# A change to a kernel

A Trainium2 kernel in Tile. Each change is traced through the code before it is run; then its result is given, and at the end why.

## The inputs

From the reference program:

~~~python
D_MODEL = 1024
BATCH = 1
SEQ = 512
DEPTH = 1
GRID_W = 64
CTX_LEN = 256
DN_HEADS = 4
DN_DK = 128
DN_DV = 128
DN_QK = DN_HEADS * DN_DK
DN_WIDTH = DN_HEADS * DN_DV
DN_CONV_DIM = 2 * DN_QK + DN_WIDTH
SHORT_CONV = 7
CHUNK = 64
CF_CH = 512
CF_K = 31
D_MIX = DN_WIDTH + CF_CH
OFF_Z = DN_CONV_DIM
OFF_BA = OFF_Z + DN_WIDTH
OFF_CF = OFF_BA + 4 * DN_HEADS
D_IN = OFF_CF + 2 * CF_CH
N_EXPERTS = 64
TOP_K = 6
N_GROUPS = 8
TOPK_GROUPS = 4
D_EXPERT = 256
D_SHARED = 256
ROUTED_SCALE = 2.5
MOE_BLOCK = 128
EPS = 1e-6
DEPTH_2 = 2
N_MIXERS = 2
N_RWKV = (DEPTH_2 + N_MIXERS - 1) // N_MIXERS
N_MLA = DEPTH_2 // N_MIXERS
NORM_EPS = 1e-6
RWKV_HEAD = 64
RWKV_HEADS = D_MODEL // RWKV_HEAD
DECAY_LORA = 64
ICLR_LORA = 64
GN_EPS = 64e-5
N_DIR = 2
MLA_HEADS = 16
QK_NOPE = 64
QK_ROPE = 32
V_HEAD = 64
Q_LORA = 384
KV_LORA = 256
MLA_GATE = MLA_HEADS * V_HEAD
MLA_IN = Q_LORA + KV_LORA + QK_ROPE + MLA_GATE
ROPE_THETA = 10000.0
Q_BLOCK = 128
_drawn_inputs = setup_inputs
def setup_inputs(seed=0):
    out = dict(first_inputs(seed))
    for name, value in second_inputs(seed + 1).items():
        if name != "x":
            out[name + "_2"] = value
    return out
def setup_inputs(seed=0):
    import zlib
    import numpy as np
    out = dict(_drawn_inputs(seed))
    spreads = {}
    factors = {'ctx': 3.147,
     'c_ctx': 4.871,
     'g_mix': 3.051,
     'dn_norm_g': 3.258,
     'cf_ln_g': 3.809,
     'cf_ln_b': 4.56,
     'g_final': 2.72,
     'norm_g_2': 3.564,
     'rwkv_w1_2': 8.0,
     'rwkv_w2_2': 8.0,
     'rwkv_a0_2': 8.0,
     'rwkv_k_k_2': 3.235,
     'rwkv_k_a_2': 3.672,
     'rwkv_lnx_g_2': 7.849,
     'rwkv_lnx_b_2': 8.0,
     'mla_q_norm_g_2': 8.0,
     'mla_w_qb_2': 3.534,
     'mla_kv_norm_g_2': 8.0}
    for name, (base, spread) in spreads.items():
        noise = np.random.default_rng([zlib.crc32(name.encode()), seed]).standard_normal(out[name].shape)
        drawn = base * np.exp(spread * noise) if base else spread * noise
        out[name] = jnp.asarray(drawn.astype(out[name].dtype))
    for name, factor in factors.items():
        out[name] = (out[name] * factor).astype(out[name].dtype)
    return out
~~~

## The kernel

This version passes the check below. Parts that the changes do not touch are left out, as marked.

~~~python
import bisect
from contextlib import ExitStack
import math
import numpy as np
import concourse.bass as bass
import concourse.tile as tile
from concourse import mybir
F32 = mybir.dt.float32
F32R = mybir.dt.float32r
BF = mybir.dt.bfloat16
I32 = mybir.dt.int32
AF = mybir.ActivationFunctionType
OP = mybir.AluOpType
AX = mybir.AxisListType
P = 128
D = 1024
KT = 8
SX = 512
SC = 256
ST = SX + SC
# ... lines 21 to 118 left out
class Plan:
# ... lines 120 to 125 left out
        self.bank = [pp.tile([P, 512], F32, name=f"bank{i}") for i in range(8)]
# ... lines 127 to 133 left out
        for key, real in (("PE", nc.tensor), ("DVE", nc.vector), ("ACT", nc.scalar), ("POOL", nc.gpsimd), ("SP", nc.sync)):
            setattr(self, {"PE": "tensor", "DVE": "vector", "ACT": "scalar", "POOL": "gpsimd", "SP": "sync"}[key], _Engine(self, key, real))
# ... lines 136 to 139 left out
        self.mode, self.pool_no, self.left, self.right, self.low = mode, 0, 0, SBCOLS, SBCOLS
        self.tile_no = self.seq = self.virt_no = 0
        self.psum_no = 0
        self.after = []
        self.reset()
    def reset(self):
# ... lines 146 to 149 left out
        self.cnt = np.zeros(cap, np.int32)
# ... lines 151 to 157 left out
    def tile_pool(self, name, bufs=1, space=None, side="left"):
        sp = {None: None, bass.MemoryType.PSUM: "PSUM", bass.MemoryType.DRAM: "DRAM"}[space]
        return _Pool(self, name, bufs, sp, side)
    def cells(self, ap):
# ... lines 162 to 165 left out
        if base >= 4 * self.nb + 4 * (VB // 512):
            c = np.array([ap.offset])
            for s, n in sorted(dims, key=lambda d: -abs(d[0])):
                c = np.unique((c[:, None] + s * (np.arange(n) if abs(s) >= 256 else np.unique(np.r_[np.arange(0, n, max(1, 256 // max(1, abs(s)))), n - 1]))).reshape(-1))
            return base + np.unique(c // 256)
        esz = 2 if ap.dtype == BF else 4
        row = dims[0][0]
# ... lines 173 to 177 left out
        for s, n in dims[1:]:
# ... lines 179 to 181 left out
            c = (c[:, None] + s * np.unique(np.r_[np.arange(0, n, k), n - 1])).reshape(-1)
        c = np.unique(c * esz // self.BUCKET)
        return (q[:, None] * self.nb + c).reshape(-1)
# ... lines 185 to 236 left out
        self.after = []
# ... lines 238 to 272 left out
            if m <= 32 and k.get("tile_position") is not None:
                c *= 0.3
            elif m <= 64 and (k.get("tile_position") is not None or int(l.shape[0]) <= 64):
# ... lines 276 to 432 left out
        p.mode = "direct"
# ... lines 434 to 440 left out
        p.mode = "rec"
# ... lines 442 to 457 left out
def _chan(a):
    a = np.asarray(a)
    n = a.shape[-1] // P
    a = a.reshape(-1, n, P)
    return np.ascontiguousarray(a.transpose(2, 0, 1).reshape(P, -1))
def _chan_taps(a):
    a = np.asarray(a)
    t, c = a.shape
    return np.ascontiguousarray(a.reshape(t, c // P, P).transpose(2, 1, 0).reshape(P, -1))
CST = {}
CSTN = [0, 0]
def _constants():
    parts = [[], []]
    grp = [0]
    def add(name, a):
        a = np.asarray(a, np.float32).reshape(P, -1)
# ... lines 474 to 494 left out
    add("glt", np.broadcast_to((g8[None, :] < g8[:, None]).reshape(1, 64), (P, 64)))
    e = np.arange(64)
    lt = np.zeros((P, 64))
# ... lines 498 to 516 left out
def _rope():
    t = np.arange(SX)
    inv = (1.0 / (np.float32(10000.0) ** (np.arange(0, 16, 2, dtype=np.float32) / np.float32(16)))).astype(np.float32)
    row, col = (t // 64).astype(np.float32), (t % 64).astype(np.float32)
    ang = np.concatenate([row[:, None] * inv, col[:, None] * inv], axis=-1).astype(np.float32).T
# ... lines 522 to 524 left out
    return np.concatenate([np.tile(c, (4, 1)), np.tile(s, (4, 1))], axis=1).astype(np.float32)
ROPE = _rope()
TBL0 = np.zeros((NSLOT, 2), np.float32)
TBL0[:, 0] = SX + np.arange(NSLOT) % 32
def host_layout(inp):
    g = {k: np.asarray(v) for k, v in inp.items()}
    o = {}
    o["xT"] = np.ascontiguousarray(g["x"][0].T.reshape(KT, P, SX).transpose(1, 0, 2))
    o["ctxT"] = np.ascontiguousarray(g["ctx"][0].T.reshape(KT, P, SC).transpose(1, 0, 2))
    o["ctx2T"] = np.ascontiguousarray(g["ctx_2"][0].T.reshape(KT, P, SC).transpose(1, 0, 2))
    vec = []
    for n in VEC:
# ... lines 537 to 541 left out
        elif n == "rwkv_r_k_2":
            a = _chan(a.reshape(1, D))
# ... lines 544 to 547 left out
    o["vec"] = np.ascontiguousarray(np.concatenate(vec, axis=1))
    o["cst"], o["cst2"] = CONSTS
    o["tbl0"] = TBL0
    o["zeros"] = np.zeros((SX + 32, D), np.float32)
    o["dnp"] = np.ascontiguousarray(np.concatenate(
        [g["dn_a_log"].reshape(-1), g["dn_dt_bias"].reshape(-1), g["router_bias"].reshape(-1)])[None, :])
    gu = np.concatenate([g["exp_w_gate"][0], g["exp_w_up"][0]], axis=2)
    o["exp_gu"] = np.ascontiguousarray(gu.reshape(64, KT, P, 512).transpose(0, 2, 1, 3).reshape(64, P, KT * 512))
    o["exp_dn"] = np.ascontiguousarray(g["exp_w_down"][0].reshape(64, 2, P, D).transpose(0, 2, 1, 3).reshape(64, P, 2 * D))
    for n in ("w_mod", "w_in", "w_out", "router_w", "sh_w_gate", "sh_w_up", "sh_w_down"):
        o[n] = np.ascontiguousarray(g[n][0])
    o["mod_w_2"] = np.ascontiguousarray(g["mod_w_2"])
    o["rwkv_w_in"] = np.ascontiguousarray(g["rwkv_w_in_2"][0])
    o["rwkv_w_out"] = np.ascontiguousarray(g["rwkv_w_out_2"][0])
    for n in ("w1", "a1"):
        o["rwkv_" + n] = np.ascontiguousarray(g[f"rwkv_{n}_2"][0].transpose(1, 0, 2).reshape(D, P))
    w2 = np.zeros((2, P, D), np.float32)
    w2[0, :64], w2[0, 64] = g["rwkv_w2_2"][0, 0], g["rwkv_w0_2"][0, 0]
    w2[1, 64:], w2[1, 0] = g["rwkv_w2_2"][0, 1], g["rwkv_w0_2"][0, 1]
    o["rwkv_w2"] = w2
    sw = np.r_[16:32, 0:16]
    mi = g["mla_w_in_2"][0]
    o["mla_w_in"] = np.ascontiguousarray(np.concatenate([mi[:, :672], mi[:, 640:672][:, sw], mi[:, 672:]], axis=1))
    qb = g["mla_w_qb_2"][0].reshape(384, 4, 4, 96)
    pe = qb[..., 64:]
    o["mla_w_qb"] = np.ascontiguousarray(np.concatenate(
        [qb[..., :64].reshape(384, 4, 256), pe.reshape(384, 4, 128), pe[..., sw].reshape(384, 4, 128)], axis=2).reshape(384, 2048))
    kvb = g["mla_w_kvb_2"][0].reshape(256, 16, 128)
    o["mla_w_kvb"] = np.ascontiguousarray(np.concatenate(
        [kvb[..., :64].reshape(256, 1024), kvb[..., 64:].reshape(256, 1024)], axis=1))
    o["mla_w_out"] = np.ascontiguousarray(g["mla_w_out_2"][0])
    o["rope"] = ROPE
    o["rwkv_a2"] = np.ascontiguousarray(g["rwkv_a2_2"][0].reshape(P, D))
    return o
def kpn(ap):
    return ap.rearrange("(k p) n -> p k n", p=P)
def inv32(tc, nc, pool, dpool, M, X, XT, U, nb, wid):
    Ms, Xs, XTs = ([a] if not isinstance(a, list) else a for a in (M, X, XT))
    L = len(Ms)
    n = L * U * nb
    assert n <= P
    scr = dpool.tile([n, 32, 32], F32, name="scrN", tag="scrN", bufs=2)
    scx = dpool.tile([2, n, 32, 32], F32, name="scrX", tag="scrX", bufs=2)
    sv = scr[:].rearrange("(l u b) i j -> l b i u j", b=nb, l=L)
    for l in range(L):
        nc.gpsimd.memset(Xs[l], 0.0)
        nc.gpsimd.memset(XTs[l], 0.0)
# ... lines 595 to 597 left out
    N = pool.tile([P, 32, 32], F32, name="fsN", tag="fsN")
    T = pool.tile([P, 32, 32], F32, name="fsT", tag="fsT")
    W = pool.tile([P, 256], F32, name="fsW", tag="fsW")
    nc.sync.dma_start(out=N[:n], in_=scr[:])
    Tf = T[:n].rearrange("p i j -> p (i j)")
    nc.gpsimd.memset(Tf, 0.0)
    nc.gpsimd.memset(Tf[:, 0:1024:33], 1.0)
    for m in range(31, 0, -1):
        c = 32 - m
        w_ = W[:n, 0:m * c].rearrange("p (m c) -> p m c", c=c)
        nc.vector.tensor_tensor(out=w_, in0=N[:n, 0:m, m:m + 1].to_broadcast([n, m, c]),
                                in1=T[:n, m:m + 1, m:32].to_broadcast([n, m, c]), op=OP.mult)
        nc.vector.tensor_tensor(out=T[:n, 0:m, m:32], in0=T[:n, 0:m, m:32], in1=w_, op=OP.subtract)
    nc.vector.tensor_copy(out=N[:n].rearrange("p i j -> p j i"), in_=T[:n])
    nc.sync.dma_start(out=scx[0], in_=T[:n])
# ... lines 613 to 635 left out
        for mode in ("size", "rec"):
# ... lines 637 to 640 left out
def _body(tc, nc, h, out, dbg, stop, es):
# ... lines 642 to 645 left out
    cpool = es.enter_context(tc.tile_pool(name="consts", bufs=1))
# ... lines 647 to 649 left out
    def ps(name):
        return psum.tile([P, 512], F32, name=name, tag="ps")
# ... lines 652 to 671 left out
    def mm(o, l, r, start=True, stop=True):
        nc.tensor.matmul(o, lhsT=l, rhs=r, start=start, stop=stop)
    modv = cpool.tile([P, 48, 2], F32, name="modv")
    modv2 = cpool.tile([P, 48, 2], F32, name="modv2")
    def silu_cols(names, name):
        sc = cpool.tile([P, KT, 32], F32, name=name)
        nc.gpsimd.memset(sc[:], 0.0)
        for r, n in enumerate(names):
            t = cpool.tile([P, KT], F32, name=f"{name}t{r}")
            nc.scalar.activation(out=t[:], in_=V(n), func=AF.Tanh, scale=0.5)
# ... lines 682 to 685 left out
    def weights(stack, bufs, cols, side="left"):
        old = dict(W)
# ... lines 688 to 695 left out
    def modulation(sc, wsrc, n0, n1, dst, bias, d0):
        for n in range(n0, n1):
# ... lines 698 to 710 left out
            nc.vector.tensor_tensor(out=dst[:, d0 + n * 4:d0 + n * 4 + 4, :],
                                    in0=pt[:, 0:8].rearrange("p (q r) -> p q r", r=2),
                                    in1=bias(n).unsqueeze(2).to_broadcast([P, 4, 2]), op=OP.add)
# ... lines 714 to 740 left out
    def bcast_rows(cols, n):
        pb = ps("pbc")
        for j in range(n):
            mm(pb[:, j * P:(j + 1) * P], cols[:, j:j + 1].to_broadcast([P, P]), ident)
        return pb
# ... lines 746 to 754 left out
    def norm_mod(pool, src, dst, N, l, r, name):
        offs = list(range(0, N, P))
        r_ = rms_cols(pool, [src(k) for k in range(KT)], offs, 1.0 / D, EPS, name)
        pb = bcast_rows(r_, len(offs))
        g_ = fma_cols(V("norm_g_2", l * 8, l * 8 + 8), modv2, l * 24 + 8, r, name + "g")
        for k in range(KT):
            nc.vector.scalar_tensor_tensor(out=dst(k), in0=src(k), scalar=g_[:, k:k + 1], in1=pb[:, :N], op0=OP.mult, op1=OP.mult)
            nc.scalar.activation(out=dst(k), in_=dst(k), func=AF.Identity, bias=modv2[:, l * 24 + k, r:r + 1])
# ... lines 763 to 765 left out
    ha0 = cpool.tile([P, 16], F32, name="ha0")
    nc.vector.tensor_scalar_mul(out=ha0[:], in0=V("rwkv_a0_2"), scalar1=0.5)
# ... lines 768 to 772 left out
    def head_rows(pool, src, N, name, mul, add, lo=None):
        n = N // P
        sq = pool.tile([P, N], F32, name=name, tag=name)
        nc.scalar.activation(out=sq[:], in_=src, func=AF.Square)
        pr = ps("phs")
        for j in range(n):
            mm(pr[:, 2 * j:2 * j + 2], sq[:, j * P:(j + 1) * P], SELH)
        x = pr[:, 0:2 * n]
        if lo is not None:
            t = cpool.tile([P, 64], F32, name="rsl", tag="rsl", bufs=2)[:, 0:2 * n]
            nc.vector.tensor_scalar(out=t, in0=x, scalar1=lo, scalar2=None, op0=OP.max)
            x = t
        r_ = rsqrt_(x, 2 * n, mul, add)
        pb = ps("phb")
        for j in range(n):
            for q in range(2):
                mm(pb[64 * q:64 * q + 64, j * P:(j + 1) * P], r_[:, 2 * j + q:2 * j + q + 1].to_broadcast([P, 64]), ident)
        return pb
    CFG_C = dict(wa=2, wb=1, wc=1024, lp=1, ST=2, BKT=2, ARB=2, M6=1, X6=1, XT6=1, VS=1, SV=1, rkk=2, kds=1, y=1, vg=1, bo=2, oy=1, per=1)
    CFG_X = dict(wa=4, wb=2, wc=1024, lp=2, a2c=2, ST=4, BKT=4, ARB=4, M6=2, X6=2, XT6=1, VS=2, SV=2, rkk=2, kds=2, y=2, vg=1, bo=2, oy=1, per=2)
    def rwkv(N, src, resid, r, Sin, S, last, side, cfg):
        NP = N // 256
        spill = dpool.tile([5, KT, P, N], F32, name=f"spill{N}")
        vsp = dpool.tile([N // P, P, D], F32, name=f"vsp{N}")
        sL = ExitStack()
        pl_ = sL.enter_context(tc.tile_pool(name="rwkvl", bufs=1, side=side))
        hidw = [pl_.tile([P, N], F32, name=f"hidw{d}") for d in range(2)]
        hida = pl_.tile([P, N], F32, name="hida")
        sA = ExitStack()
        weights(sA, cfg["wa"], 2048, side)
        pA_ = sA.enter_context(tc.tile_pool(name="rwkva", bufs=1, side=side))
        hp = pA_.tile([P, KT, N + 2], F32, name="hp")
        nc.gpsimd.memset(hp[:, :, 0:1], 0.0)
        nc.gpsimd.memset(hp[:, :, N + 1:N + 2], 0.0)
        norm_mod(pA_, src, lambda k: hp[:, k, 1:N + 1], N, 0, r, "n2")
# ... lines 808 to 811 left out
        def lerp(j):
            lp = pA_.tile([P, KT, N], F32, name="lp", tag="lp", bufs=cfg["lp"])
            for k in range(KT):
                nc.vector.scalar_tensor_tensor(out=lp[:, k], in0=xx[:, k], scalar=V("rwkv_mu_2", j * 8 + k), in1=hp[:, k, 1:N + 1],
                                               op0=OP.mult, op1=OP.add)
            return lp
        def stage():
            return pA_.tile([P, N], F32, name="stage", tag="stage", bufs=3)
        def proj(j, dst):
            lp = lerp(j)
            for m2 in range(4):
                w = wslot("rwin", nc.sync, rw_in[j][:, :, m2 * 256:(m2 + 1) * 256], KT, 256)
                for mi in range(2):
                    m = m2 * 2 + mi
                    pp_ = ps("prw")
                    for k in range(KT):
                        mm(pp_[:, :N], w[:, k, mi * P:(mi + 1) * P], lp[:, k], start=(k == 0), stop=(k == KT - 1))
                    dst(m, pp_[:, :N])
        for j, nm in ((4, "rwkv_w1"), (5, "rwkv_a1")):
            lp = lerp(j)
            w = wslot(nm, nc.sync, kpn(h[nm]), KT, P)
            ph_ = ps("plora")
            for k in range(KT):
                mm(ph_[:, :N], w[:, k, :], lp[:, k], start=(k == 0), stop=(k == KT - 1))
            if j == 4:
# ... lines 837 to 840 left out
                nc.scalar.activation(out=hidw[0][0:64], in_=ph_[0:64, :N], func=AF.Tanh)
                nc.scalar.activation(out=hidw[1][64:128], in_=ph_[64:128, :N], func=AF.Tanh)
            else:
                nc.scalar.copy(out=hida[:], in_=ph_[:, :N])
# ... lines 845 to 848 left out
        def kdst(m, p_):
# ... lines 850 to 854 left out
            pb = head_rows(pA_, kk[:], N, "ksq", 1.0, 0.0, 1e-24)
            nc.vector.tensor_tensor(out=kk[:], in0=kk[:], in1=pb[:, :N], op=OP.mult)
# ... lines 857 to 868 left out
        def gdst(m, p_):
            s_ = stage()
            nc.scalar.activation(out=s_[:], in_=p_, func=AF.Tanh, scale=0.5)
# ... lines 872 to 879 left out
        weights(sB, cfg["wb"], cfg["wc"], side)
        pw = sB.enter_context(tc.tile_pool(name="rwkvb", bufs=1, side=side))
        def T(shape, name, bufs=None):
            return pw.tile([P] + shape, F32, name=name, tag=name, bufs=bufs or cfg.get(name, 1))
        rkk, kds, ys, seen, st = {}, {}, {}, set(), {}
        vtk = vsp[:].rearrange("t p c -> (t p) c").rearrange("(c i) n -> i c n", i=64)
        def prep(ct, p, M):
            o = {}
            st[ct, p] = o
            if p == 0:
                rkk[ct] = T([3, N], "rkk")
                nc.sync.dma_start(out=rkk[ct][:], in_=spill[0:3, ct].rearrange("j p n -> p j n"))
                kds[ct] = T([N], "kds")
            w2c = T([2, P], "w2c")
            a2c = T([P], "a2c")
            nc.sync.dma_start(out=w2c[:], in_=h["rwkv_w2"].rearrange("d p n -> p d n")[:, :, ct * P:(ct + 1) * P])
            nc.sync.dma_start(out=a2c[:], in_=h["rwkv_a2"][:, ct * P:(ct + 1) * P])
            rng = [p * 256, (NP - 1 - p) * 256]
            o["rng"] = rng
            o["ST"] = T([2, 4, 2, P], "ST")
            o["BKT"] = T([2, 4, P], "BKT")
# ... lines 901 to 906 stand in the diff
                r_, k_, kk = rkk[ct][:, 0, tk], rkk[ct][:, 1, tk], rkk[ct][:, 2, tk]
                pz = ps("pz")
                for t in range(2):
                    mm(pz[:, t * P:(t + 1) * P], hidw[d][:, t0 + t * P:t0 + (t + 1) * P], w2c[:, d, :])
# ... lines 911 to 930 stand in the diff
                nc.vector.scalar_tensor_tensor(out=BK[:, :, 0, :], in0=c4(t1[:]), scalar=0.5, in1=c4(enL[:]), op0=OP.mult, op1=OP.mult)
# ... lines 932 to 938 stand in the diff
                else:
                    seen.add((ct, t0))
                    nc.gpsimd.tensor_tensor(out=kd, in0=th[:], in1=k_, op=OP.mult)
                nc.vector.tensor_tensor(out=BK[:, :, 1, :], in0=c4(kd), in1=c4(enL[:]), op=OP.mult)
                for q in range(2):
                    hl = slice(64 * q, 64 * q + 64)
                    nc.vector.scalar_tensor_tensor(out=o["ST"][hl, d, :, q, 0:64], in0=c4(kk[hl]), scalar=-1.0,
                                                   in1=eL[hl, :, exc:exc + 64], op0=OP.mult, op1=OP.mult)
                    nc.gpsimd.tensor_tensor(out=o["ST"][hl, d, :, q, 64:128], in0=c4(r_[hl]), in1=eL[hl, :, inc:inc + 64], op=OP.mult)
                pA, pB = ps("pA"), ps("pB")
                for c in range(4):
                    for q in range(2):
                        hl = slice(64 * q, 64 * q + 64)
                        ho = slice(64 - 64 * q, 128 - 64 * q)
                        st_, bk = o["ST"][hl, d, c, q, :], BK[hl, c]
# ... lines 954 to 961 left out
                nc.scalar.activation(out=M[:, d * 4:d * 4 + 4, :], in_=cv(pA[:])[:, :, 0:64], func=AF.Copy, scale=-1.0)
                nc.vector.tensor_tensor(out=o["ARB"][:, d], in0=cv(pA[:])[:, :, 64:128],
                                        in1=mk[:, 64:128].unsqueeze(1).to_broadcast([P, 4, 64]), op=OP.mult)
                for q in range(2):
                    ho = slice(64 - 64 * q, 128 - 64 * q)
                    nc.vector.tensor_tensor(out=o["ST"][ho, d, :, q, :], in0=cv(pB[:])[ho],
                                            in1=mk[ho].unsqueeze(1).to_broadcast([64, 4, P]), op=OP.mult)
                BKs = T([4, P], "BKs")
                nc.gpsimd.tensor_tensor(out=BKs[:], in0=BK[:].rearrange("p c a i -> p c (a i)"),
                                        in1=o["PC"][:, :, d:d + 1].to_broadcast([P, 4, P]), op=OP.mult)
                pt = ps("pbkt")
                for c in range(4):
                    nc.tensor.transpose(pt[:, c * P:(c + 1) * P], BKs[:, c, :], ident)
                nc.scalar.copy(out=o["BKT"][:, d], in_=cv(pt[:]))
        def level(ct, p, M, X, XT):
            pq = ps("pq6")
            for u in range(8):
# ... lines 979 to 986 stand in the diff
                for q in range(2):
                    hl = slice(64 * q, 64 * q + 64)
                    if u < 4:
                        mm(pd[hl, u * 64:(u + 1) * 64], QT[hl, u, :], X[hl, u, :])
                    else:
                        mm(pd[hl, u * 64:(u + 1) * 64], X[hl, u, :], QT[hl, u, :])
            pv = pd[:].rearrange("p (u i) -> p u i", u=8)
            nc.vector.tensor_tensor(out=X[:, 0:4], in0=X[:, 0:4], in1=pv[:, 0:4], op=OP.subtract)
            nc.vector.tensor_tensor(out=X[:, 4:8], in0=XT[:, 4:8], in1=pv[:, 4:8], op=OP.subtract)
            st[ct, p]["XF"] = X
        def scan_start(ct, p):
            o = st[ct, p]
            VS, SV = T([4, 2, 2, 64], "VS"), T([4, 2, 2, 64], "SV")
            o["VS"], o["SV"] = VS, SV
            cc = slice(ct * P, (ct + 1) * P)
            for d in range(2):
                c0 = o["rng"][d] // 64
                v = vtk[:, c0:c0 + 4, cc].rearrange("i c (q v) -> i c q v", q=2)
                nc.sync.dma_start(out=SV[64:128, :, d], in_=v)
                nc.sync.dma_start(out=VS[64:128, :, d, 0], in_=v[:, :, 0])
                nc.sync.dma_start(out=VS[0:64, :, d, 1], in_=v[:, :, 1])
                for q in range(2):
                    hl = slice(64 * q, 64 * q + 64)
                    src_, dst = S if p else Sin, VS[hl, 0 if d == 0 else 3, d, q]
# ... lines 1011 to 1014 left out
            o["py"] = ps("pyacc")
            tc.after = [o["XF"]]
            nc.tensor.matmul(o["py"][:, :N], lhsT=zb[:, 0:P], rhs=zb[:, 0:N], start=True, stop=False)
        def scan_step(ct, p, s_):
            o = st[ct, p]
            VS, SV, ST, XF, py = o["VS"], o["SV"], o["ST"], o["XF"], o["py"]
            cs = [s_, 3 - s_]
            px = ps("pX")
            for d in range(2):
                for q in range(2):
                    hl = slice(64 * q, 64 * q + 64)
                    mm(px[hl, d * 64:(d + 1) * 64], ST[:, d, cs[d], q, 0:64], VS[:, cs[d], d, q, :])
            xs = T([2, 64], "xs", 2)
            nc.scalar.copy(out=xs[:], in_=px[:, 0:P].rearrange("p (d v) -> p d v", d=2))
            pa = px[:, P:2 * P]
            for d in range(2):
                for q in range(2):
                    hl = slice(64 * q, 64 * q + 64)
                    mm(pa[hl, d * 64:(d + 1) * 64], XF[hl, d * 4 + cs[d], :], xs[hl, d, :])
            pav = pa.rearrange("p (d v) -> p d v", d=2)
            so = T([2, 64], "so", 2)
            for d in range(2):
                nc.scalar.copy(out=SV[0:64, cs[d], d, 0], in_=pav[0:64, d])
# ... lines 1038 to 1049 stand in the diff
                        dst = VS[hl, cs[d] + 1 - 2 * d, d, q] if s_ < 3 else S[hl, ct, d]
                        nc.vector.scalar_tensor_tensor(out=dst, in0=VS[hl, cs[d], d, q], scalar=o["PC"][hl, cs[d], d:d + 1],
                                                       in1=pSv[hl, d], op0=OP.mult, op1=OP.add)
            for d in range(2):
                c0 = o["rng"][d] + cs[d] * 64
                for q in range(2):
                    hl = slice(64 * q, 64 * q + 64)
                    mm(py[hl, c0:c0 + 64], VS[:, cs[d], d, q, :], ST[:, d, cs[d], q, 64:128], start=False, stop=False)
                    sa = SV[0:64, cs[d], d, 0, :] if q == 0 else so[64:128, d, :]
                    mm(py[hl, c0:c0 + 64], sa, o["ARB"][hl, d, cs[d], :], start=False, stop=False)
        def scan_end(ct, p):
            py = st[ct, p]["py"]
            nc.tensor.matmul(py[:, :N], lhsT=zb[:, 0:P], rhs=zb[:, 0:N], start=False, stop=True)
            if p == 0:
                ys[ct] = T([N], "y")
                nc.scalar.copy(out=ys[ct][:], in_=py[:, :N])
            else:
                nc.vector.tensor_tensor(out=ys[ct][:], in0=ys[ct][:], in1=py[:, :N], op=OP.add)
        oy, bos = {}, {}
        def bonus(ct):
            bo = T([N], "bo")
# ... lines 1071 to 1077 stand in the diff
        def readout(ct):
            y = ys[ct][:]
# ... lines 1080 to 1086 stand in the diff
            oy[ct // 4] = o_
            nc.vector.scalar_tensor_tensor(out=o_[:, ct % 4], in0=y, scalar=0.5, in1=vg[:], op0=OP.mult, op1=OP.mult)
        def w_out(a):
            n = W["cols"] // 4 // P
            for m2 in range(KT // n):
                w = wslot("rwo", nc.sync, rw_out[:, 4 * a:4 * a + 4, m2 * n * P:(m2 + 1) * n * P], 4, n * P)
                for mi in range(n):
                    m = m2 * n + mi
                    po = ps("prwo")
                    for k in range(4):
                        mm(po[:, :N], w[:, k, mi * P:(mi + 1) * P], oy[a][:, k], start=(k == 0), stop=(k == 3))
                    nc.vector.scalar_tensor_tensor(out=resid(m), in0=po[:, :N], scalar=modv2[:, 16 + m, r:r + 1], in1=resid(m),
                                                   op0=OP.mult, op1=OP.add)
        per = cfg["per"]
        for c0 in range(0, KT, per):
            cts = range(c0, c0 + per)
            for p in range(NP):
                M, X, XT = (T([per, 8, 64], n) for n in ("M6", "X6", "XT6"))
                for i, ct in enumerate(cts):
                    prep(ct, p, M[:, i])
                    if p == NP - 1:
                        bonus(ct)
                inv32(tc, nc, pw, dpool, *(a[:].rearrange("p l u i -> p (l u) i") for a in (M, X, XT)), 8 * per, 4, 64)
                for i, ct in enumerate(cts):
                    level(ct, p, M[:, i], X[:, i], XT[:, i])
# ... lines 1112 to 1130 left out
    def ctx_part():
        with ExitStack() as s3:
# ... lines 1133 to 1140 left out
            pi = s3.enter_context(tc.tile_pool(name="mlac", bufs=1, side="right"))
# ... lines 1142 to 1164 left out
    for _ in range(0 if skip1 else 1):
      with ExitStack() as s1:
# ... lines 1167 to 1170 left out
        pz2 = sq_.enter_context(tc.tile_pool(name="p0z", bufs=2))
# ... lines 1172 to 1178 left out
        xinv = bcast_rows(rms_cols(p1, [hx[:, k, :] for k in range(KT)], [0, P, 2 * P, 3 * P], 1.0 / D, EPS, "rx"), 4)
        cinv = bcast_rows(rms_cols(p1, [hc[:, k, :] for k in range(KT)], [0, P], 1.0 / D, EPS, "rc"), 2)
        gx = fma_cols(V("g_mix"), modv, 8, 0, "gx")
        gc_ = fma_cols(V("g_mix"), modv, 8, 1, "gcx")
        for k in range(KT):
            nc.vector.scalar_tensor_tensor(out=hx[:, k, :], in0=hx[:, k, :], scalar=gx[:, k:k + 1], in1=xinv[:],
                                           op0=OP.mult, op1=OP.mult)
            nc.scalar.activation(out=hx[:, k, :], in_=hx[:, k, :], func=AF.Identity, bias=modv[:, k, 0:1])
            nc.vector.scalar_tensor_tensor(out=hc[:, k, :], in0=hc[:, k, :], scalar=gc_[:, k:k + 1], in1=cinv[:, :SC],
                                           op0=OP.mult, op1=OP.mult)
            nc.scalar.activation(out=hc[:, k, :], in_=hc[:, k, :], func=AF.Identity, bias=modv[:, k, 1:2])
# ... lines 1190 to 1192 left out
        NT = SX + 3 + SC
# ... lines 1194 to 1211 left out
        nc.scalar.activation(out=nea[:], in_=dnp[:, 0:8], func=AF.Exp)
        for t in range(6):
            nc.scalar.activation(out=beta[:, t], in_=bav[:, t, :, 0], func=AF.Tanh, scale=0.5)
# ... lines 1215 to 1218 left out
        nc.scalar.activation(out=sp1[:], in_=sp1[:], func=AF.Exp, scale=-1.0)
        nc.scalar.activation(out=sp1[:], in_=sp1[:], func=AF.Ln, bias=1.0)
# ... lines 1221 to 1231 left out
        nc.scalar.activation(out=negc[:], in_=gcol[:], func=AF.Exp)
# ... lines 1233 to 1239 left out
        wip = ph.enter_context(tc.tile_pool(name="wip", bufs=1))
        def qkv_head(hd):
            for kind in (1, 0, 2):
# ... lines 1243 to 1245 left out
                px = ps("px")
                for k in range(KT):
                    mm(px[:], w[:, k, :], hx[:, k, :], start=(k == 0), stop=(k == KT - 1))
# ... lines 1249 to 1251 left out
                nc.scalar.copy(out=raw[:, 3:515], in_=px[:])
# ... lines 1253 to 1270 left out
                th = wip.tile([P, NT], F32, name="th", tag="th")
                nc.scalar.activation(out=th[:, :n], in_=acc, func=AF.Tanh, scale=0.5)
                nc.vector.scalar_tensor_tensor(out=acc, in0=th[:, :n], scalar=1.0, in1=acc, op0=OP.add, op1=OP.mult)
                if kind < 2:
# ... lines 1275 to 1277 left out
                    pb = bcast_rows(r_, 4)
                    nc.vector.tensor_tensor(out=acc[:, :SX], in0=acc[:, :SX], in1=pb[:], op=OP.mult)
                    if kind:
                        pb = bcast_rows(r_[:, 4:6], 2)
                        nc.vector.tensor_tensor(out=acc[:, SX + 3:], in0=acc[:, SX + 3:], in1=pb[:, :SC], op=OP.mult)
                if kind:
                    dst, sc_ = (ktok, 1.0) if kind == 1 else (vtok, 0.5)
                    for t0, nt in ((0, 4), (4, 2)):
# ... lines 1286 to 1288 left out
                        nc.scalar.activation(out=dst[:, hd, t0:t0 + nt], in_=pt[:, :nt * P].rearrange("p (h c) -> p h c", h=nt),
                                             func=AF.Copy, scale=sc_)
# ... lines 1291 to 1296 left out
        def z_head(hd):
            w = load_win(1536 + hd * P, P)
            pz = ps("pz")
            for k in range(KT):
                mm(pz[:], w[:, k, :], hx[:, k, :], start=(k == 0), stop=(k == KT - 1))
            th = pz2.tile([P, SX], F32, name="zt", tag="zt")
            nc.scalar.activation(out=th[:], in_=pz[:], func=AF.Tanh, scale=0.5)
            nc.vector.scalar_tensor_tensor(out=zs[:, hd, :], in0=th[:], scalar=1.0, in1=pz[:], op0=OP.add, op1=OP.mult)
        def cf_tile(i):
            wa = load_win(2064 + i * P, P)
            wb = load_win(2576 + i * P, P)
            pa, pb = ps("pa"), ps("pb")
            for k in range(KT):
                mm(pb[:], wb[:, k, :], hx[:, k, :], start=(k == 0), stop=(k == KT - 1))
            for k in range(KT):
                mm(pa[:], wa[:, k, :], hx[:, k, :], start=(k == 0), stop=(k == KT - 1))
            th = pz2.tile([P, SX], F32, name="zt", tag="zt")
            nc.scalar.activation(out=th[:], in_=pb[:], func=AF.Tanh, scale=0.5)
            cy = pz2.tile([P, SX], F32, name="cy", tag="cy")
            nc.vector.scalar_tensor_tensor(out=cy[:], in0=th[:], scalar=1.0, in1=pa[:], op0=OP.add, op1=OP.mult)
# ... lines 1317 to 1334 left out
        dl = ph.enter_context(tc.tile_pool(name="delta", bufs=1))
        S0 = {}
        egl = {}
        MM, XX, XTT, AT, QD = {}, {}, {}, {}, {}
        def delta_prep(hd):
            M = dl.tile([P, 12, P], F32, name="M", tag="M")
            A = dl.tile([P, 4, 2, P], F32, name="A", tag="A", bufs=2)
            Q = dl.tile([P, 4, 2, P], F32, name="Q", tag="Q", bufs=2)
            MM[hd], AT[hd], QD[hd] = M, A, Q
            gls = p0.tile([P, 6, 2], F32, name="gl", tag="gl", bufs=4)
            kds_ = p0.tile([P, 6, 2], F32, name="kd", tag="kd", bufs=4)
            for t in range(6):
# ... lines 1347 to 1355 left out
                nc.scalar.activation(out=eg[:], in_=pr, func=AF.Exp)
# ... lines 1357 to 1362 left out
                nc.scalar.activation(out=kd, in_=kd, func=AF.Exp)
# ... lines 1364 to 1373 left out
                nc.scalar.activation(out=dec[:, 0], in_=dec[:, 0], func=AF.Exp)
                nc.scalar.activation(out=dec[:, 1], in_=dec[:, 1], func=AF.Exp, scale=-1.0)
                if t < 4:
                    nc.scalar.activation(out=dec[:, 2], in_=dec[:, 2], func=AF.Exp)
                    nc.vector.tensor_tensor(out=A[:, t], in0=dec[:, 0:3:2],
                                            in1=pk[:, P:2 * P].unsqueeze(1).to_broadcast([P, 2, P]), op=OP.mult)
                for d in range(2):
                    nc.vector.scalar_tensor_tensor(out=M[:, t * 2 + d, :], in0=pk[:, 0:P], scalar=beta[:, t, d, hd:hd + 1],
                                                   in1=dec[:, d], op0=OP.mult, op1=OP.mult)
        def delta_inv(hd):
            M = MM[hd]
            X = dl.tile([P, 12, P], F32, name="X", tag="X", bufs=2)
            XT = dl.tile([P, 12, P], F32, name="XT", tag="XT")
            inv32(tc, nc, dl, dpool, M[:], X[:], XT[:], 12, 4, P)
            for s in (32, 64):
                for t in range(3):
                    pq = ps("pq")
                    for u in range(4):
                        mm(pq[:, u * P:(u + 1) * P], M[:, t * 4 + u, :], XT[:, t * 4 + u, :])
                    q = dl.tile([P, 4, P], F32, name="QT", tag="QT")
                    nc.vector.tensor_tensor(out=q[:], in0=pq[:].rearrange("p (u i) -> p u i", u=4),
# ... lines 1395 to 1415 left out
        def delta_scan(hd):
            X, A, Q = XX[hd], AT[hd], QD[hd]
            order = {0: [4, 5, 0, 1, 2, 3], 1: [5, 4, 3, 2, 1, 0]}
            S = {0: None, 1: None}
            for st in range(6):
                for d in range(2):
# ... lines 1422 to 1429 left out
                    px = ps("pks")
                    if S[d] is not None:
                        mm(px[:, 0:P], kT[:, hd, tcol(t):tcol(t) + P], S[d][:])
                        sc_ = negc[:, t, 0, hd:hd + 1] if d == 0 else nbegc[:, t, hd:hd + 1]
                        nc.vector.scalar_tensor_tensor(out=y[:], in0=px[:, 0:P], scalar=sc_, in1=v, op0=OP.mult, op1=OP.add)
                        v = y[:]
                    pv = px[:, P:2 * P]
                    mm(pv, X[:, t * 2 + d, :], v)
                    if st < 5:
                        v2 = dl.tile([P, P], F32, name="v2", tag=f"v2{d}")
                        nc.scalar.activation(out=v2[:], in_=pv, func=AF.Copy, scale=kd[:, d:d + 1])
                    if t < 4:
                        vn = dl.tile([P, P], F32, name="vn", tag=f"vn{d}")
                        if d == 0:
                            nc.scalar.activation(out=vn[:], in_=pv, func=AF.Copy, scale=beta[:, t, 0, hd:hd + 1])
# ... lines 1445 to 1455 left out
                    if st < 5:
                        pS = ps("pS")
                        mm(pS[:, 0:P], ktok[:, hd, t, :], v2[:])
                        Sn = dl.tile([P, P], F32, name="S", tag=f"S{d}", bufs=2)
                        if S[d] is None:
                            nc.vector.tensor_copy(out=Sn[:], in_=pS[:, 0:P])
                        else:
                            nc.vector.scalar_tensor_tensor(out=Sn[:], in0=S[d][:], scalar=gl[:, d:d + 1], in1=pS[:, 0:P],
# ... lines 1464 to 1482 left out
        p3 = s1.enter_context(tc.tile_pool(name="p3", bufs=1))
        for hd in range(4):
            r_ = rms_cols(p3, [oT[:, hd, :]], [0, P, 2 * P, 3 * P], 4.0 / P, 4 * EPS, "on")
            pb = bcast_rows(r_, 4)
            nc.vector.tensor_tensor(out=oT[:, hd, :], in0=oT[:, hd, :], in1=pb[:], op=OP.mult)
# ... lines 1488 to 1496 left out
        pb = bcast_rows(r_, 4)
        hlb = p3.tile([P, 4], F32, name="hlb")
        nc.vector.tensor_scalar_mul(out=hlb[:], in0=V("cf_ln_b"), scalar1=0.5)
        for i in range(4):
            a = hT[:, 4 + i, :]
            nc.vector.scalar_tensor_tensor(out=a, in0=a, scalar=V("cf_ln_g", i), in1=pb[:], op0=OP.mult, op1=OP.mult)
            nc.scalar.activation(out=a, in_=a, func=AF.Identity, scale=0.5, bias=hlb[:, i:i + 1])
            th = p3.tile([P, SX], F32, name="ct", tag="ct", bufs=2)
            nc.scalar.activation(out=th[:], in_=a, func=AF.Tanh)
            nc.vector.scalar_tensor_tensor(out=a, in0=th[:], scalar=1.0, in1=a, op0=OP.add, op1=OP.mult)
# ... lines 1507 to 1520 left out
    for _ in range(0 if skip1 else 1):
      with ExitStack() as s2:
# ... lines 1523 to 1526 left out
        hdr = dpool.tile([SX + 32, D], F32, name="hdr")
        racc = dpool.tile([SX + 32, D], F32, name="racc")
# ... lines 1529 to 1536 left out
        pb = bcast_rows(r_, 4)
# ... lines 1538 to 1553 left out
        sg = sel[:].rearrange("p t (g e) -> p (t g) e", e=8)
# ... lines 1555 to 1774 left out
                    py = ps("py")
# ... lines 1776 to 1801 left out
            py = ps("py")
# ... lines 1803 to 1860 left out
        pb = bcast_rows(r_, 4)
# ... lines 1862 to 1873 left out
    with ExitStack() as s4:
# ... lines 1875 to 1885 left out
        with ExitStack() as s5:
            pi = s5.enter_context(tc.tile_pool(name="mlai", bufs=1))
# ... lines 1888 to 1908 left out
            for c0, n in ((0, 256), (256, P)):
                w = wslot("mwi", nc.sync, mwi[:, :, c0:c0 + n], KT, n)
                for m in range(n // P):
                    pq = ps("pmq")
# ... lines 1913 to 1915 left out
            for t, nt, N, gn in ((qcn, 3, SX, "mla_q_norm_g_2"), (kvn, 2, ST, "mla_kv_norm_g_2")):
                r_ = rms_cols(pi, [t[:, i] for i in range(nt)], list(range(0, N, P)), 1.0 / (nt * P), EPS, gn)
                for o, n in ((0, SX), (SX, N - SX)):
                    if n:
                        pb = bcast_rows(r_[:, o // P:(o + n) // P], n // P)
# ... lines 1921 to 1930 left out
            for m2 in range(4):
                w = wslot("mwi", nc.sync, mwi[:, :, 704 + m2 * 256:704 + (m2 + 1) * 256], KT, 256)
                for m in range(2):
# ... lines 1934 to 1936 left out
                    th = pi.tile([P, SX], F32, name="gth", tag="gth", bufs=2)
# ... lines 1938 to 1940 left out
        pa = sa.enter_context(tc.tile_pool(name="mlaa", bufs=2))
        wkn = wslot("mwkn", nc.sync, kpn(h["mla_w_kvb"])[:, :, :D], 2, D)
        wqb = h["mla_w_qb"].rearrange("(k p) n -> p k n", p=P)
        for g in range(4):
            wq = wslot("mwq", nc.sync, wqb[:, :, g * 512:(g + 1) * 512], 3, 512)
            Q = [pa.tile([P, SX], F32, name=f"Q{i}", tag=f"Q{i}") for i in range(4)]
            pq = [ps("pqb") for _ in range(4)]
# ... lines 1948 to 2025 left out
        pb = bcast_rows(r_, 4)
# ... lines 2027 to 2042 left out
~~~

## The check

Each version is built for the chip and then run in the instruction-level simulator with its race detector on. The run must end, and the outputs must be finite and agree with the reference within bounds. A version can fail by a data race, a semaphore race, a deadlock, NaN or inf, wrong values, a read of memory that it has not written, or a refusal by the build. The simulator fills memory that was never written with NaN and refuses most reads of bytes that still belong to an earlier tile. Tile gives a tile its slot at its first write; tiles of one tag take their slots in the order in which the code first writes them, while other ready work may be reordered; a deadlock over slots is found when the kernel is built. The race detector takes semaphore waits and drains, with what follows from them, as order. Queue order serves between TensorE's matmuls and transposes, except in the row-tile case below; on another engine it does not order a compute instruction's write after an earlier compute instruction's read, whatever the distance. It also counts as data races, when nothing orders them, two engines on one PSUM bank and 32-partition quadrant, reads included; two matmuls from different row tiles of one tiling mode into one bank and quadrant; and two Pool instructions in which different Q7 cores both read or both write the same 16 partitions, the cores being counted from each operand's start partition. A wait on an engine's compute instruction covers its earlier compute instructions. Most reads of SBUF or PSUM bytes last written under another tensor's name are refused, padding included.

## Change 1, to the kernel above

~~~diff
--- before.py
+++ after.py
@@ -901,6 +901,9 @@
             o["ARB"] = T([2, 4, 64], "ARB")
             o["PC"] = T([4, 2], "PC", 6)
             c4 = lambda a: a.rearrange("p (c i) -> p c i", c=4)
+            pa = ps("pa")
+            for d in range(2):
+                mm(pa[:, 256 * d:256 * d + 256], a2c[64 * d:64 * d + 64, :], hida[64 * d:64 * d + 64, rng[d]:rng[d] + 256])
             for d in range(2):
                 t0 = rng[d]
                 tk = slice(t0, t0 + 256)
@@ -911,20 +914,19 @@
                 sg = T([256], "sg")
                 nc.scalar.activation(out=sg[:], in_=pz[:, 0:256], func=AF.Tanh, scale=0.5)
                 nc.vector.tensor_scalar(out=sg[:], in0=sg[:], scalar1=0.5, scalar2=0.5, op0=OP.mult, op1=OP.add)
-                pL = ps("pL")
+                pL = pz[:, 256:512]
                 for t in range(2):
                     mm(pL[:, t * P:(t + 1) * P], sg[:, t * P:(t + 1) * P], C("tri_f") if d == 0 else C("tri_b"))
-                mm(pL[:, 256:512], a2c[64 * d:64 * d + 64, :], hida[64 * d:64 * d + 64, tk])
                 eL = T([4, 65], "eL")
                 enL = T([256], "enL")
                 one, inc, exc = (0, 1, 0) if d == 0 else (64, 0, 1)
                 nc.gpsimd.memset(eL[:, :, one:one + 1], 1.0)
-                nc.scalar.activation(out=eL[:, :, inc:inc + 64], in_=c4(pL[:, 0:256]), func=AF.Exp)
-                nc.scalar.activation(out=enL[:], in_=pL[:, 0:256], func=AF.Exp, scale=-1.0)
+                nc.scalar.activation(out=eL[:, :, inc:inc + 64], in_=c4(pL), func=AF.Exp)
+                nc.scalar.activation(out=enL[:], in_=pL, func=AF.Exp, scale=-1.0)
                 end = 64 if d == 0 else 0
                 nc.gpsimd.tensor_copy(out=o["PC"][:, :, d:d + 1], in_=eL[:, :, end:end + 1])
                 th = T([256], "th")
-                nc.scalar.activation(out=th[:], in_=pL[:, 256:512], func=AF.Tanh, scale=0.5, bias=ha0[:, d * 8 + ct:d * 8 + ct + 1])
+                nc.scalar.activation(out=th[:], in_=pa[:, 256 * d:256 * d + 256], func=AF.Tanh, scale=0.5, bias=ha0[:, d * 8 + ct:d * 8 + ct + 1])
                 BK = T([4, 2, 64], "BK")
                 t1 = T([256], "t1")
                 nc.vector.scalar_tensor_tensor(out=t1[:], in0=th[:], scalar=1.0, in1=kk, op0=OP.add, op1=OP.mult)
@@ -932,7 +934,7 @@
                 nc.scalar.activation(out=th[:], in_=th[:], func=AF.Identity, scale=hka[:, ct, 0:1], bias=hka[:, ct, 1:2])
                 kd = kds[ct][:, tk]
                 if (ct, t0) in seen:
-                    kd2 = T([256], "kd2")
+                    kd2 = T([256], "sg")
                     nc.gpsimd.tensor_tensor(out=kd2[:], in0=th[:], in1=k_, op=OP.mult)
                     nc.gpsimd.tensor_tensor(out=kd, in0=kd, in1=kd2[:], op=OP.add)
                     kd = kd2[:]
@@ -979,8 +981,8 @@
                 for q in range(2):
                     hl = slice(64 * q, 64 * q + 64)
                     mm(pq[hl, u * 64:(u + 1) * 64], M[hl, u, :], XT[hl, u, :])
-            QT = T([8, 64], "BKs")
-            nc.vector.tensor_tensor(out=QT[:], in0=pq[:].rearrange("p (u i) -> p u i", u=8),
+            QT = M
+            nc.vector.tensor_tensor(out=QT, in0=pq[:].rearrange("p (u i) -> p u i", u=8),
                                     in1=C("q6").unsqueeze(1).to_broadcast([P, 8, 64]), op=OP.mult)
             pd = ps("pd6")
             for u in range(8):
@@ -1038,12 +1040,12 @@
                 nc.vector.tensor_copy(out=SV[0:64, cs[d], d, 1], in_=pav[64:128, d])
             nc.scalar.copy(out=so[64:128], in_=pav[64:128])
             if not (last and p == NP - 1 and s_ == 3):
-                pS = ps("pS6")
+                pS = px[:, 2 * P:3 * P]
                 for d in range(2):
                     for q in range(2):
                         hl = slice(64 * q, 64 * q + 64)
                         mm(pS[hl, d * 64:(d + 1) * 64], o["BKT"][:, d, cs[d], 64 * q:64 * q + 64], SV[:, cs[d], d, q, :])
-                pSv = pS[:, 0:P].rearrange("p (d v) -> p d v", d=2)
+                pSv = pS.rearrange("p (d v) -> p d v", d=2)
                 for d in range(2):
                     for q in range(2):
                         hl = slice(64 * q, 64 * q + 64)
@@ -1071,7 +1073,7 @@
             nc.vector.scalar_tensor_tensor(out=bo[:], in0=kds[ct][:], scalar=V("rwkv_r_k_2", ct), in1=rkk[ct][:, 0], op0=OP.mult, op1=OP.mult)
             pbo = ps("pbo")
             mm(pbo[:, :N], C("bones"), bo[:])
-            v = T([N], "vg")
+            v = T([N], "v")
             nc.sync.dma_start(out=v[:], in_=spill[3, ct])
             nc.vector.tensor_tensor(out=bo[:], in0=pbo[:, :N], in1=v[:], op=OP.mult)
             bos[ct] = bo
@@ -1080,7 +1082,7 @@
             vg = T([N], "vg")
             nc.sync.dma_start(out=vg[:], in_=spill[4, ct])
             bo = bos[ct]
-            pb = head_rows(pw, y, N, "ysq", 1.0 / 64, 64e-5)
+            pb = head_rows(pw, y, N, "v", 1.0 / 64, 64e-5)
             nc.vector.scalar_tensor_tensor(out=y, in0=y, scalar=V("rwkv_lnx_g_2", ct), in1=pb[:, :N], op0=OP.mult, op1=OP.mult)
             nc.vector.scalar_tensor_tensor(out=y, in0=y, scalar=V("rwkv_lnx_b_2", ct), in1=bo[:], op0=OP.add, op1=OP.add)
             o_ = T([4, N], "oy") if ct % 4 == 0 else oy[ct // 4]
~~~

### Trace

1. The hunks, in order.
- Hunk 1: a new PSUM tile `pa = ps("pa")` (tag "ps", [128,512] fp32, one bank) gets two matmuls, d=0 and d=1, ahead of the d loop.
- Hunk 2: `pL` becomes `pz[:, 256:512]`. The a2 matmul leaves the d loop, and the Tanh for `th` reads `pa`.
- Hunk 3: `kd2` moves to tag "sg".
- Hunk 4: `QT` becomes `M` itself instead of a "BKs" tile.
- Hunk 5: `pS` becomes `px[:, 256:384]` instead of its own bank.
- Hunk 6: bonus's `v` moves from tag "vg" to tag "v".
- Hunk 7: the `head_rows` square tile moves from tag "ysq" to tag "v".

2. Hunk 1, operands by hand. The line is `mm(pa[:, 256 * d:256 * d + 256], a2c[64 * d:64 * d + 64, :], hida[64 * d:64 * d + 64, rng[d]:rng[d] + 256])`.
- d=0: lhsT is `a2c[0:64, 0:128]`, rhs is `hida[0:64, rng0:rng0+256]`, and the output is `pa[0:128, 0:256]`.
- d=1: lhsT is `a2c[64:128, 0:128]`, rhs is `hida[64:128, rng1:rng1+256]`, and the output is `pa[0:128, 256:512]`.
- With N=256, NP=1 and rng=[0,0]. With N=512, rng=[0,256] at p=0 and [256,0] at p=1. Every range stays inside `hida`.
- `a2c` is written by its `dma_start` above, and `hida` by `nc.scalar.copy(out=hida[:], ...)`. Both come before the read.

3. Do the two matmuls collide?
- K=64 and M=128 for both, so they share one tiling mode.
- The Trainium skill, "TensorE: Matmul & The Clock Gate", says the row tile follows the operands' start partition. So d=0 is row tile 0 and d=1 is row tile 64.
- The same page says matmuls in distinct row groups run concurrently.
- Both outputs span partitions 0..127, all four quadrants, of one tile of 512 fp32. That is 2 KiB, one bank.
- The Trainium skill, "PSUM — Partial Sum Buffer", says different row tiles may not access one bank at once. It adds that such a pair of writes into one bank and quadrant raises the collision error.
- The disjoint columns, 0:256 and 256:512, do not help, since the rule goes by bank and quadrant.

4. What orders them?
- They are adjacent on the TensorE queue. No ScalarE or VectorE access of `pa` lies between them, because the first reader, the Tanh of d=0, comes after both in the code.
- The second matmul's inputs are the same two tiles as the first's. Any wait it carries is on a DMA or on ScalarE, and none of those follows from the first matmul's completion.
- Tile gives two TensorE instructions queue order only, and the check does not accept queue order across row tiles.
- Before the change each d wrote its a2 product into its own `pL = ps("pL")`, so the two row tiles wrote separate tiles.
- The `Plan` class, which places tiles and issues instructions, is mostly left out. It is not guessed at here.
- On the printed lines nothing orders this pair. It occurs in the first `prep` call, ct=0, p=0.

5. The passing code has 64-row matmuls in `level`. Is that the same pattern? `mm(pq[hl, ...], M[hl, u, :], XT[hl, u, :])` sends row tile 0 to partitions 0..63 and row tile 64 to partitions 64..127. Those are different quadrants of the bank. The new pair overlaps on all four quadrants, so step 4 stands.

6. The start flags on `pa`. Both matmuls have `start=True`. The second clears the written-bits of the bank but leaves the data, and nothing accumulates afterwards. Columns 0:256 keep d=0's product. `pa` stays live across both trips of d, while the `pL` tile is gone. The slot count of "ps" is in lines left out.

7. Hunk 2, `pL` inside `pz`.
- `pz[:, 0:256]` is written by two K=128 matmuls and read by ScalarE into `sg`. VectorE then rescales `sg`.
- The tri matmuls read `sg`, so they wait on VectorE, which waited on that ScalarE read. TensorE's write to the bank therefore follows the read.
- Columns 256:384 and 384:512 are both written with `start=True` before the two Exp activations read `pL`.
- `c4(pL)` splits 256 columns into 4 × 64, matching `eL[:, :, inc:inc + 64]`. Only ScalarE reads the bank afterwards. This hunk is sound.

8. Hunk 3, tag "sg" with one slot ("sg" has no cfg entry, so bufs=1).
- `sg` is last read by the tri matmuls, which precede `kd2`'s first write.
- `kd2` is read by the Pool add and by `BK[:, :, 1, :]` on VectorE, both in the same trip.
- The next `sg` waits for those reads, and none of them needs the next `sg`.
- For N=256 the branch is taken at d=1. For N=512 it is taken on both d at p=1. Both tiles are [128,256] fp32, and there is no cycle.

9. Hunk 4, `QT = M`. VectorE writes `M[:, i]` from `pq`, so it waits on the 16 matmuls that fill `pq`. Those are the last readers of the old `M`. `inv32`'s printed use of `M` precedes `level`, and part of it is left out. The shape [128,8,64] matches. With per=2, `level` for i=0 writes only `M[:, 0]`, and `M[:, 1]` stays intact for i=1.

10. Hunk 5, `pS` in `px` columns 256:384.
- The `pS` matmuls are K=128, M=64, the same mode and row tile as the first `px` matmuls. The `pa` matmuls of `scan_step` are K=64 and write separate quadrants by q.
- The `pS` matmuls read `SV`, which ScalarE and VectorE write from `pav`.
- `nc.scalar.copy(out=so[64:128], in_=pav[64:128])` is not an input of `pS`. Tile serialises same-bank pairs of two engines within one tile, so the write waits for it, provided `Plan` keeps that tracking.
- `start=True` clears bits only, and no group is open in `px`. This access is of moderate risk and arises later than step 4.

11. Hunks 6 and 7, tag "v" with one slot, both tiles [128,N] fp32.
- In code order, bonus's `v` for each ct of the group is written by DMA and read by one VectorE multiply.
- The square tile in `readout` follows. It is written in full by the Square activation before the matmuls read it.
- The next group's `v` waits for those matmuls, which need nothing from the next group.
- Tag "ysq" goes and tag "v" comes at the same size, so SBUF use does not grow.

12. Weighing. Hunks 2, 3, 4, 6 and 7 close on printed lines, and hunk 5 is covered by cross-engine tracking. Hunk 1 puts two matmuls from row tiles 0 and 64 of one tiling mode into one bank and the same quadrants with only queue order between them. This holds on every schedule and is met in the first `prep`. The remaining doubt is whether the unprinted `Plan` lines insert a wait there. The forecast is a data race on the `pa` bank.

Verdict before the run: it fails with a data race (chance of passing: 17 in 100).

### Result

The version failed with a data race.

~~~text
PsumBankConflict: PSUM bank conflict (core 0): PE WRITE(bank3_65) and the earlier PE WRITE(bank3_65) both use PSUM bank 3, partitions 0-31, and nothing orders them: the earlier instruction is PE instruction #2604 and engine PE is only synchronized with PE instructions through #2581. PSUM collision: two Tensor Engine matmuls from different row tiles (stationary operands at SBUF partitions 0 and 64, tiling mode 64x128) write the same PSUM bank quadrant (partitions 0-127 and 0-127) without ordering. The PE array runs different row tiles of one tiling mode concurrently; on trn2 this is NRT error 1004 (PSUM_COLLISION) at 4 or more fp32 columns per matmul and silently wrong sums at 1-2 columns.
Prior Instruction I-5699 :  PE Matmult wait:S[Activation_49]>=459 out=[dt.float32@bank3_65_set:[[512, 128], [1, 256]]] in=[dt.float32@arena_58_set+45008:[[53200, 64], [1, 256]], dt.float32@arena_58_set+26592:[[53200, 64], [1, 128]]] start_tensor_calc=True stop_tensor_calc=True tile_size=(64, 128) tile_position=(0, 0) 
Current Instruction I-5712 :  PE Matmult out=[dt.float32@bank3_65_set+256:[[512, 128], [1, 256]]] in=[dt.float32@arena_58_set+3449808:[[53200, 64], [1, 256]], dt.float32@arena_58_set+3431392:[[53200, 64], [1, 128]]] start_tensor_calc=True stop_tensor_calc=True tile_size=(64, 128) tile_position=(64, 0)  update:S[PE_49]+=2
~~~

## Trying a fix

Steps 3 and 4 found this: instructions I-5699 and I-5712 are the d=0 and d=1 `pa` matmuls, stationary partitions 0 and 64, mode 64x128, both in bank 3. A repair must give each row tile its own PSUM tile; merging the two d loops does.

~~~diff
--- before.py
+++ after.py
@@ -902,8 +902,7 @@
             o["PC"] = T([4, 2], "PC", 6)
             c4 = lambda a: a.rearrange("p (c i) -> p c i", c=4)
-            pa = ps("pa")
             for d in range(2):
+                pa = ps("pa")
                 mm(pa[:, 256 * d:256 * d + 256], a2c[64 * d:64 * d + 64, :], hida[64 * d:64 * d + 64, rng[d]:rng[d] + 256])
-            for d in range(2):
                 t0 = rng[d]
                 tk = slice(t0, t0 + 256)
~~~

Each d now owns its `pa`. If both land in one bank, the second matmul must first wait for the Tanh that read the first, and that Tanh waited for its matmul. PSUM demand is two tiles per d, `pz` and `pa`, as in the passing kernel's `pz` and `pL`. What remains is a fault that the first one hid, most likely in the shared `px` or the reuse of `M`; both look ordered. Chance of passing: 83 in 100.

The patched version passed the check.

The run confirms that one `pa` tile for each d removes the conflict, and that the remaining hunks pass together; no hunk was tested alone, and the patched version was not run on a chip. The fault is cured. Given up are the shared `pa` bank and the issue of the d=1 product ahead of the first trip of d, so each trip of `prep` again takes `pz` and one more PSUM tile before `pA` and `pB`. Two sentences of the try need correcting: a trip takes at least five tiles of tag "ps" in all (`pz`, `pa`, `pA`, `pB`, `pt`), not two, and a tile for each row tile is one possible repair, not the only one. That a reused bank waits for its readers rests on slot handling in lines left out.

## Why change 1 failed

The rule that decides is in the Trainium skill, "PSUM — Partial Sum Buffer": matmuls of different row tiles may not access one bank at once, and software must order them. Before the change each d had its own `pL = ps("pL")`, so the products shared no live tile, and a reuse of the bank waited for its readers.

A chip can meet the fault: that page records error 1004 for such writes at 4 or more fp32 columns, and here there are 256 (not run on a chip).

The trace in hindsight. Steps 3 and 4 decided it, and their finding holds. Step 4's "adjacent on the TensorE queue" is shown for the code only: the message does not give the second matmul's place on the queue. Step 12 overstates in saying that hunks 4, 6 and 7 close on printed lines: step 9 leaves part of `inv32` open, and the call of `readout`, on which step 11 rests, is left out. Step 4 left open what the `Plan` lines do; the message settles that no wait covering the first matmul came before the second in the schedule that was run. Step 12's "on every schedule" goes beyond that, since another schedule could place such a wait between them. In the message both operands of the second matmul start exactly 64 rows of 53200 elements after those of the first, so `rng[0]` equals `rng[1]`, and the pair belongs to N=256 and p=0. The message does not name ct, so step 4's "ct=0" is only likely. Step 10 leaned on bank tracking in `Plan`, which is left out as well. The patched version keeps `QT = M` and `pS = px[:, 2 * P:3 * P]` and passes, so those doubts close for the simulator. Step 6's doubt about one `pa` live across both trips is not tested by it, since each trip now has its own. The trace named no second fault, and the run showed none.

To carry over. When a change gathers matmuls with K below 128 into one PSUM tile, compare the operands' start partitions and the output quadrants: different row tiles of one tiling mode that write the same bank and quadrant unordered collide even at disjoint columns. Separate banks, separate quadrants, a wait for the first matmul or an explicit drain between them, or zero-padding to one row tile cures this.
